# A change to a kernel

A Trainium2 kernel in raw Bass. Each change is traced through the code before it is run; then its result is given, and at the end why.

## The inputs

From the reference program:

~~~python
D_MODEL = 1024
BATCH = 1
SEQ = 256
DEPTH = 1
HEAD_DIM = 64
BRANCH_WIDTH = D_MODEL // 2
N_BRANCH = 3
CONV_WIDTH = BRANCH_WIDTH
CONV_K = 3
FOX_HEADS = BRANCH_WIDTH // HEAD_DIM
SWA_HEADS = BRANCH_WIDTH // HEAD_DIM
SWA_KV_HEADS = 2
SWA_GROUP = SWA_HEADS // SWA_KV_HEADS
WINDOW = 128
BLOCK = 128
N_BUCKETS = 32
MAX_DISTANCE = WINDOW
MEM_LEN = 256
X_HEADS = 4
X_HEAD_DIM = D_MODEL // X_HEADS
_FF_RAW = -(-8 * D_MODEL // 3)
D_FF = -(-_FF_RAW // 256) * 256
IN_COLS = (3 * CONV_WIDTH + 3 * FOX_HEADS * HEAD_DIM + FOX_HEADS
           + (SWA_HEADS + 2 * SWA_KV_HEADS) * HEAD_DIM + N_BRANCH * D_MODEL)
RMS_EPS = 1e-6
NEG_INF = -1e30
HG_HEADS = 8
HG_KEY_DIM = 128
HG_VAL_DIM = D_MODEL // HG_HEADS
HG_KEY = HG_HEADS * HG_KEY_DIM
HG_VAL = HG_HEADS * HG_VAL_DIM
HG_CHUNK = 64
SG_GROUPS = 8
SG_GROUP_DIM = 64
SG_WIDTH = SG_GROUPS * SG_GROUP_DIM
SG_CHUNK = 128
FFN_HIDDEN = ((8 * D_MODEL // 3 + 255) // 256) * 256
PLE_DIM = 256
EPS = 1e-6
def setup_inputs(seed=0):
    out = dict(first_inputs(seed))
    for name, value in second_inputs(seed + 1).items():
        if name != "x":
            out[name + "_2"] = value
    return out
def setup_inputs(seed=0):
    import zlib
    import numpy as np
    out = dict(_drawn_inputs(seed))
    spreads = {}
    factors = {'sink': 7.578,
     'xattn_norm_g': 4.187,
     'mem_norm_g': 2.726,
     'hg_norm_2': 2.713,
     'sg_ln_g_2': 2.677,
     'sg_ln_b_2': 5.68}
    for name, (base, spread) in spreads.items():
        noise = np.random.default_rng([zlib.crc32(name.encode()), seed]).standard_normal(out[name].shape)
        drawn = base * np.exp(spread * noise) if base else spread * noise
        out[name] = jnp.asarray(drawn.astype(out[name].dtype))
    for name, factor in factors.items():
        out[name] = (out[name] * factor).astype(out[name].dtype)
    return out
~~~

## The kernel

This version passes the check below. Parts that the changes do not touch are left out, as marked.

~~~python
import numpy as np
import concourse.bass as bass
from concourse import mybir
F32 = mybir.dt.float32
F32R = mybir.dt.float32r
U8 = mybir.dt.uint8
ALU = mybir.AluOpType
ACT = mybir.ActivationFunctionType
X_AXIS = mybir.AxisListType.X
P = 128
T = 256
EPS = 1e-6
# ... lines 13 to 27 left out
def constants():
# ... lines 29 to 43 left out
    small = np.zeros((32, 768), np.float32)
    small[:, 0:384] = (np.arange(32)[:, None] == bucket[None, :]) & inside[None, :]
    small[0:8, 384:768] = np.where(inside, 0.0, NEG)[None, :]
    return {"c_big": big, "c_masks": masks, "c_small": small}
class Signal:
    def __init__(self, nc, name):
        self.sem, self.n, self.at = nc.alloc_semaphore(name), 0, {}
        self.counted = False
    def up(self, what):
        self.n += 1
        assert self.at.get(what, self.n) == self.n, what
        self.at[what] = self.n
        return self.sem, 1
    def on(self, what):
        return self.sem, self.at[what] if self.counted else 1
# ... lines 59 to 61 left out
    def then_inc(self, *_):
        return self
# ... lines 64 to 68 left out
def build(nc, d, out):
    def at(name, shape, dt, kb):
        return nc.alloc_sbuf_tensor_at(name, shape, dt, offset=BASE + int(kb * KB))
# ... lines 72 to 74 left out
    def sem(name):
        return nc.alloc_semaphore(name)
# ... lines 77 to 91 left out
    X = at("xres", [P, 8, T], F32, 96)
# ... lines 93 to 115 left out
    YH = at("y_hi", [P, 12, T], F32R, 104)
    YL = at("y_lo", [P, 12, T], F32R, 116)
    bias = at("bias", [P, 8, 256], F32, 128)
    Lb = [at(f"lb{i}", [P, 384], F32, 136 + 1.5 * i) for i in range(3)]
    PT = [at(f"pt{i}", [P, 384], F32, kb) for i, kb in enumerate((140.5, 142, 203, 204.5))]
    small = at("small", [32, 768], F32, 120)
    bt = at("bt", [8, 384], F32, 124)
# ... lines 123 to 129 stand in the diff
    xL = [at(f"xl{i}", [P, 2, T], F32, 192 + 2 * i) for i in range(2)]
    xPT = [at(f"xpt{i}", [P, 2, T], F32, 196 + 2 * i) for i in range(2)]
    OX = (at("ox_hi", [P, 8, T], F32R, 104), at("ox_lo", [P, 8, T], F32R, 112))
    PR = pair("pr", 22, 104)
    silu = [at(f"silu{i}", [P, 2, T], F32, 148 + 2 * i) for i in range(4)]
    prod = [at(f"prod{i}", [P, 2, T], F32, 156 + 2 * i) for i in range(4)]
# ... lines 136 to 184 left out
    st = sc[:, 176:188]
    mv = sc[:, 188:192]
    var = sc[:, 96:98]
    banks = [nc.alloc_psum_tensor(f"ps{i}", [P, 1024], F32) for i in range(4)]
    Sb = [banks[2][:, 0:512], banks[2][:, 512:1024]]
# ... lines 190 to 195 stand in the diff
    def by_rows(s):
        return banks[s][:, :].rearrange("p (t n) -> p t n", t=2)
    ENDS = [(0, 0, 512), (1, 0, 256), (1, 256, 512)]
    def end_at(end):
        return (banks[0][:, 0:512], banks[0][:, 512:768], banks[2][:, 0:256])[end]
# ... lines 201 to 205 left out
        return mg[:, :, 512 * g:512 * g + 512]
    def rows4(R, nm=4):
        return R[:, :].unsqueeze(1).broadcast_to([P, nm, T])
    def g_col(name, k):
        return GC[:, G_AT[name] + k:G_AT[name] + k + 1]
# ... lines 211 to 217 stand in the diff
    def signal(name):
        signals.append(Signal(nc, name))
        return signals[-1]
    unit_done, half_done = signal("pe_unit"), signal("pe_half")
    pe_turn, pe_sum, pe_score, pe_val = (signal(f"pe_{n}") for n in ("turn", "sum", "score", "value"))
    hi_done, a_split, a_evac, a_stat, a_soft, a_mix = (signal(f"act_{n}") for n in (
        "hi", "split", "evac", "stat", "soft", "mix"))
    p_pad = signal("pool_pad")
    lo_done, v_split, v_evac, v_stat, v_soft, v_mix = (signal(f"dve_{n}") for n in (
# ... lines 227 to 345 left out
    def sync(e):
# ... lines 347 to 358 left out
        x_v = d["x"].rearrange("a (t p) n -> p (a t) n", p=P)
        m_v = d["mem"].rearrange("a (t p) n -> p (a t) n", p=P)
        e.dma_start(ident[:, :], d["c_big"][:, 0:128]).then_inc(s_id, 16)
        e.dma_start(x_tm[:, :, 0:256], x_v[:, :, 0:256]).then_inc(s_x[0], 16)
        fetch(0)
        e.dma_start(x_tm[:, :, 256:512], x_v[:, :, 256:512]).then_inc(s_x[1], 16)
        fetch(1)
        e.dma_start(x_tm[:, :, 512:1024], x_v[:, :, 512:1024]).then_inc(s_x[2], 16)
        e.dma_start(small[:, :], d["c_small"]).then_inc(s_small, 16)
# ... lines 368 to 390 left out
        e.wait_ge(s_scr, 16)
        for g in range(8):
            e.dma_start(bias[16 * g:16 * g + 16, :, :],
                        bass.AP(scratch, 127 - 16 * g, [[383, 16], [16 * 384, 8], [1, 256]])).then_inc(s_bias, 16)
        fetch_for("svf", "sq", "cc")
        e.dma_start(mk[:, :, :], d["c_masks"].rearrange("p (l n) -> p l n", l=5)).then_inc(s_mk, 16)
# ... lines 397 to 405 stand in the diff
            fetch_for_pair(e, fetch, "mo", k)
        fetch_for("mk0", "mk1", "xq0", "xq1", "mv0", "mv1")
        for k in range(2):
            fetch_for_pair(e, fetch, "xo", k)
        def gating_loads():
            e.wait_ge(*v_split.on(("ox", 3)))
# ... lines 412 to 431 left out
        e.wait_ge(*v_split.on(("ao", 1, 1)))
# ... lines 433 to 446 left out
    def tensor(e):
# ... lines 448 to 454 left out
        def unit(name, i, H, s, ready=None, free=None, K=8, nm=4, width=P, off=0):
# ... lines 456 to 463 left out
            if k0 + nk == K:
                tiles.sort()
            last_wait = None
            for at_, (m, kk) in enumerate(tiles):
# ... lines 468 to 471 left out
                for j, (a, b) in enumerate(((wh, hi_x), (wh, lo_x), (wl, hi_x))):
                    mm = e.matmul(ps[0:width, m * T:(m + 1) * T], a[:, kk, m * width:(m + 1) * width], b[:, off + k, :],
                                  start=k == 0 and j == 0 and m % 2 == 0, stop=k == K - 1 and j == 2,
# ... lines 475 to 477 left out
                elif k == K - 1 and m == 1:
                    mm.then_inc(*half_done.up((name, 0)))
        def piece(name, H, s, ready=None, free=None, K=8, last=False, middle=None, direct=(), early=None):
            last_wait = None
            for n, k0, nk in U[name]:
# ... lines 483 to 487 left out
                if last and k0 + nk == K:
                    tiles.sort()
                for m, kk in tiles:
# ... lines 491 to 496 left out
                    if early is not None and m == 1 and k == K - 4:
                        early()
                    c, at_ = slice(m * P, (m + 1) * P), 512 * m
                    if m in direct:
                        for j, (a, b) in enumerate(((wh, H[0]), (wh, H[1]), (wl, H[0]))):
                            mm = e.matmul(banks[s][:, at_:at_ + T], a[:, kk, c], b[:, k, :], start=k == 0 and j == 0,
                                          stop=k == K - 1 and j == 2, skip_group_check=True)
                    else:
                        e.matmul(banks[s][:, at_:at_ + 512], wh[:, kk, c], H[2][:, :, k, :], start=k == 0, stop=False,
                                 skip_group_check=True)
                        mm = e.matmul(banks[s][:, at_ + T:at_ + 512], wl[:, kk, c], H[0][:, k, :], start=False,
                                      stop=k == K - 1, skip_group_check=True)
                    if last and m == 0 and k == K - 1:
# ... lines 510 to 533 left out
        def both(names, H, ss, ready=None, frees=(None, None), between=None, K=8, **kw):
# ... lines 535 to 539 left out
        def unit_tm(name, i, H, s, free=None, ncol=512, K=8, off=0):
            n, k0, nk = U[name][i]
            wh, wl = weights(n)
            if free is not None:
                e.wait_ge(*free)
            arrived(n)
            for t in range(2):
                for kk in range(nk):
                    k = k0 + kk
                    for j, (a, b) in enumerate(((wh, H[0]), (wh, H[1]), (wl, H[0]))):
                        mm = e.matmul(banks[s][:, t * 512:t * 512 + ncol], b[:, off + k, t * P:(t + 1) * P],
                                      a[:, kk, 0:ncol], start=k == 0 and j == 0, stop=k == K - 1 and j == 2,
                                      skip_group_check=True)
            mm.then_inc(*unit_done.up(("unit", n)))
        def turn(name, src, s, g, free, ks=range(4)):
            if free is not None:
                e.wait_ge(*free)
            for k in ks:
                for t_ in range(2):
                    mm = e.transpose(banks[s][:, k * T + t_ * P:k * T + t_ * P + P],
                                     src[:, t_, (4 * g + k) * P:(4 * g + k + 1) * P], ident[:, :])
                if k % 2:
                    mm.then_inc(*pe_turn.up((name, g, k // 2)))
        def rows_of(name, s, free):
# ... lines 564 to 568 left out
            mm.then_inc(*pe_sum.up(f"rows {name}"))
# ... lines 570 to 630 left out
        e.transpose(banks[3][:, 512:528], g_tm[0:16, :], ident[0:16, 0:16]).then_inc(*pe_turn.up("gains a"))
        e.wait_ge(s_x[0], 16)
        turn("x", x_tm, 1, 0, None, (0, 1))
        keep_busy(4)
        def x_ready(k):
            return v_split.on(("x", k // 2))
# ... lines 637 to 639 left out
        for j, (a, b) in enumerate(((wh, HA[0]), (wh, HA[1]), (wl, HA[0]))):
            if j == 1:
                e.wait_ge(*v_split.on(("x", 0)))
            elif j == 2:
                e.wait_ge(*lo_done.on(n))
            for k in range(2):
                if j == 0 and k == 1:
                    e.wait_ge(s_x[1], 16)
                    turn("x", x_tm, 1, 0, None, (2, 3))
# ... lines 649 to 656 left out
        turn("x", x_tm, 2, 1, None)
        unit("fq", 1, HA, 0, x_ready)
        e.wait_ge(s_small, 16)
        e.wait_ge(s_rb, 16)
        e.matmul(banks[3][0:8, 0:384], relb, small[:, 0:384], start=True, stop=True).then_inc(*pe_sum.up("rel"))
        unit("fq", 2, HA, 0, x_ready)
        rows_of("x", 3, v_stat.on("bt"))
        unit("fq", 3, HA, 0, x_ready)
# ... lines 665 to 675 stand in the diff
        turn("mem", m_tm, 3, 1, v_split.on(("mem", 1)))
        for i, (n, k0, nk) in enumerate(U["svf"]):
            wh, wl = weights(n)
            if i == 0:
                e.wait_ge(*v_evac.on("fk"))
# ... lines 681 to 688 left out
        def scores(i):
# ... lines 690 to 695 left out
            if i == 0:
                e.wait_ge(*p_pad.on("heads"))
                e.wait_ge(*v_evac.on("fk"))
                e.wait_ge(*a_evac.on(("fv", 1)))
# ... lines 700 to 710 left out
            e.matmul(S[:, P:P + T], qq[:, P:T], kk_[:, 0:T], start=False, stop=True,
                     skip_group_check=True).then_inc(*pe_score.up(("attn", i)))
        def probs(i):
            L = Lb[i % 3]
            e.wait_ge(*v_soft.on(("p", i)))
            if i == 0:
                e.wait_ge(*v_stat.on(("rows", "mem")))
            if i >= 1:
                e.wait_ge(*a_soft.on(("pt", i - 1)))
            for j in range(3):
                mm = e.transpose(Tb[:, j * P:(j + 1) * P], L[:, j * P:(j + 1) * P], ident[:, :])
            mm.then_inc(*pe_turn.up(("attn", i)))
        def values(j):
            e.wait_ge(*a_soft.on(("pt", 4 * j + 3)))
            if j == 2:
                e.wait_ge(*a_evac.on("sv"))
            if j >= 1:
                e.wait_ge(*v_split.on(("y", j - 1)))
# ... lines 729 to 737 left out
            mm.then_inc(*pe_val.up(("attn", j)))
# ... lines 739 to 746 left out
        rows_of("mem", 3, v_split.on(("mem", 3)))
        e.wait_ge(*a_evac.on("sv"))
# ... lines 749 to 751 left out
        mm.then_inc(*pe_turn.up("sk"))
        unit("sq", 1, HA, 0)
        attention(1)
        linear("cc", HA, 1, None, a_evac.on("sv"), lambda i: attention(2 + i))
        linear("cu", HA, 0, None, v_evac.on("sq"), lambda i: attention(4 + i))
        gate_free = (v_evac.on("cc"), a_stat.on(("gate", 0)), v_evac.on("cb"), *(a_stat.on(("gate", g)) for g in (1, 2, 3)))
        for g in range(6):
            for i in range(2):
                unit_tm(f"gate{g}", i, HA, GATE_BANK[g], gate_free[g] if i == 0 else None)
                attention((6 if g == 0 else 8 + 2 * g) + i)
            if g == 0:
                linear("cb", HA, 0, None, v_evac.on("cu"), lambda i: attention(8 + i))
        Y = (YH, YL)
        e.wait_ge(*v_split.on("conv"))
        unit_tm("br00", 0, Y, 2, v_soft.on(("max", 15)), K=4)
        e.wait_ge(*v_split.on(("y", 1)))
# ... lines 768 to 781 stand in the diff
                turn("mg", mg, 3, 1, v_evac.on("br11"))
        both(("mo0", "mo1"), MG, (0, 1), lambda k: v_split.on(("mg", k // 4)),
             (v_evac.on("br10"), v_split.on(("mg", 0))), turn_merged)
        def h_ready(name):
            return lambda k: v_split.on((name, k // 2))
        def x_scores(h):
# ... lines 788 to 790 left out
            if h >= 2:
                e.wait_ge(*a_soft.on(("xexp", h - 2)))
# ... lines 793 to 797 left out
        def x_probs(h):
            e.wait_ge(*v_soft.on(("xp", h)))
            if h >= 1:
                e.wait_ge(*a_soft.on(("xpt", h - 1)))
# ... lines 802 to 805 left out
            mm.then_inc(*pe_turn.up(("cross", h)))
        def x_values(h):
            O = x_out(h)
            e.wait_ge(*a_soft.on(("xpt", h)))
            e.wait_ge(*a_evac.on((f"mv{h // 2}", 1)))
            if h == 2:
                e.wait_ge(*v_split.on(("ox", 0)))
# ... lines 813 to 816 left out
            mm.then_inc(*pe_val.up(("cross", h)))
        def ox_ready(k):
            return v_split.on(("ox", k // 2))
        linear("mk0", MN, 2, None, v_evac.on("br12"))
        linear("mk1", MN, 3, None, v_split.on(("mg", 1)))
# ... lines 822 to 829 left out
        unit_tm("mv0", 0, MN, 1, v_evac.on("xq0"))
# ... lines 831 to 834 left out
        unit_tm("mv0", 1, MN, 1)
        unit_tm("mv1", 0, MN, 0, v_evac.on("xq1"))
# ... lines 837 to 839 left out
        unit_tm("mv1", 1, MN, 0)
        x_probs(3)
        unit("xo0", 0, OX, 1, ox_ready, a_evac.on(("mv0", 1)))
        x_values(2)
        x_values(3)
        unit("xo1", 0, OX, 0, ox_ready, a_evac.on(("mv1", 1)))
        unit("xo0", 1, OX, 1, ox_ready)
        unit("xo1", 1, OX, 0, ox_ready)
        def ffn(b, ss, ready, free_of, sums_bank, sums_free, name):
            def norm_sums():
                column_sums(name, nsq, sums_bank, sums_free, v_stat.on(("fold", name)))
            for i in range(PIECES):
# ... lines 852 to 858 left out
                if b == "a" and i == 3:
# ... lines 860 to 863 left out
                    mm.then_inc(*pe_turn.up("ws"))
                if b == "a" and i == 0:
                    norm_sums()
        def free_a(i):
            if i == 0:
                return v_split.on(("ox", 3)), v_split.on(("ox", 3))
# ... lines 870 to 873 left out
        for i in range(4):
            free = (v_evac.on("ag9"), v_evac.on("au9"), v_stat.on(("ad", 0)), v_stat.on(("ad", 1)))[i]
            piece(f"ad{i}", PR, i % 2, (lambda k: v_split.on(("prod a", k // 2))) if i == 0 else None, free, K=22)
# ... lines 877 to 907 left out
        def mix_values(i):
# ... lines 909 to 912 left out
            e.wait_ge(*a_evac.on((f"zi{i}", 1)))
            e.wait_ge(*(a_evac.on(("zv", 1)) if i == 0 else v_evac.on("bo")))
            for j in range(2):
# ... lines 916 to 923 left out
                mm.then_inc(*pe_val.up(("mix", i, j)))
# ... lines 925 to 993 left out
        mm.then_inc(*pe_turn.up("p"))
# ... lines 995 to 1044 left out
        for i in range(2):
            e.wait_ge(*(a_stat.on(("ln", "post ffn")) if i == 0 else a_evac.on(("pp", 1))))
            for t_ in range(2):
                for k in range(4):
                    mm = e.transpose(banks[(1, 3)[i]][:, 512 * t_ + k * P:512 * t_ + (k + 1) * P],
                                     X[:, 4 * i + k, t_ * P:(t_ + 1) * P], ident[:, :])
            mm.then_inc(*pe_turn.up(("out", i)))
# ... lines 1052 to 1062 left out
    def scalar(e):
        def hi(n):
# ... lines 1065 to 1068 left out
            if n not in ring:
                e.wait_ge(*(v_stat.on(("merged2", 1, 1)) if n == U["ple0"][0][0] else v_split.on(("prod b", PIECES - 1))))
            elif ring.index(n) >= SPLIT:
                e.wait_ge(*unit_done.on(("unit", ring[ring.index(n) - SPLIT])))
            e.activation(h, r, ACT.Copy).then_inc(*hi_done.up(n))
        def hi_quarter(n, j):
# ... lines 1075 to 1079 left out
            mm = e.activation(h[:, c], r[:, c], ACT.Copy)
# ... lines 1081 to 1088 left out
        def scaled_hi(name, H_, g, src2, gain):
            for k in range(2):
                mm = e.activation(H_[0][:, 2 * g + k, :], src2(k), ACT.Copy, scale=gain(2 * g + k))
            mm.then_inc(*a_split.up((name, g)))
        def norm_hi(name, H_, gname, s, g, js=(0, 1)):
            for j in js:
                e.wait_ge(*pe_turn.on((name, g, j)))
                scaled_hi(name, H_, 2 * g + j, lambda k: banks[s][:, (2 * j + k) * T:(2 * j + k + 1) * T],
                          lambda c: g_col(gname, c))
        def rs_tm(name, src, col):
# ... lines 1099 to 1102 left out
            e.activation(sc[:, col:col + 2], sc[:, col:col + 2], ACT.Ln, bias=epsc,
                         scale=1.0 / 1024).then_inc(*a_stat.up(("ln", name)))
            e.wait_ge(*a_stat.on(("ln", name)))
            e.activation(sc[:, col:col + 2], sc[:, col:col + 2], ACT.Exp, bias=zero,
                         scale=-0.5).then_inc(*a_stat.up(("rs", name)))
        def evac_tm(name, s, dst, col=None):
            e.wait_ge(*whole(name))
            for t_ in range(2):
                e.activation(dst(t_), banks[s][:, t_ * 512:t_ * 512 + 512], ACT.Copy,
                             scale=1.0 if col is None else sc[:, col + t_:col + t_ + 1]).then_inc(*a_evac.up((name, t_)))
# ... lines 1113 to 1121 left out
        def inverse_root(name, R, src, ready, scale=1.0 / 1024, bias=epsc):
            e.wait_ge(*ready)
            e.activation(R, src, ACT.Ln, bias=bias, scale=scale).then_inc(*a_stat.up(("ln", name)))
            e.wait_ge(*a_stat.on(("ln", name)))
            e.activation(R, R, ACT.Exp, bias=zero, scale=-0.5).then_inc(*a_stat.up(("r", name)))
# ... lines 1127 to 1133 left out
        e.wait_ge(*pe_turn.on(("x", 0, 0)))
        e.activation(HA[0][:, 0, :], banks[1][:, 0:T], ACT.Copy, scale=g_col("mix_norm_g", 0)).then_inc(
            *a_split.up("first block"))
        e.wait_ge(*loaded[0])
        e.activation(h[:, 0:512], r[:, 0:512], ACT.Copy).then_inc(*a_split.up("first half"))
        e.activation(HA[0][:, 1, :], banks[1][:, T:2 * T], ACT.Copy, scale=g_col("mix_norm_g", 1)).then_inc(
            *a_split.up(("x", 0)))
        e.activation(h[:, 512:1024], r[:, 512:1024], ACT.Copy).then_inc(*hi_done.up(0))
        norm_hi("x", HA, "mix_norm_g", 1, 0, (1,))
        hi(1)
        norm_hi("x", HA, "mix_norm_g", 2, 1)
        hi(2)
# ... lines 1146 to 1151 stand in the diff
        hi(5)
# ... lines 1153 to 1158 stand in the diff
        e.wait_ge(*p_pad.on("heads"))
        for t_ in range(2):
            v_t = banks[2][:, t_ * 512:t_ * 512 + 512].rearrange("p (m u c) -> p m u c", u=2, c=64)
            for u in range(2):
                mm = e.activation(fv[u][:, t_, :, OWN[u]], v_t[:, :, u, :], ACT.Copy, scale=sc[:, 22 + t_:23 + t_])
            mm.then_inc(*a_evac.up(("fv", t_)))
        norm_hi("mem", MN, "mem_norm_g", 3, 1)
        hi(U["svf"][0][0] + 2)
        e.wait_ge(*pe_sum.on("rows x"))
# ... lines 1168 to 1173 stand in the diff
            for u in range(2):
                by_parity = banks[1][:, 512 * t_ + T:512 * t_ + T + 16].rearrange("p (w m u) -> p u w m", w=2, u=2)[:, u]
                e.activation(skf[:, t_, OTHER[u]].rearrange("p (w c) -> p w c", w=2)[:, :, 0:4], by_parity, ACT.Copy,
                             scale=r_t)
            for u in range(2):
                mm = e.activation(sv[u][:, t_, OWN[u]], banks[1][:, 512 * t_ + 64 * u:512 * t_ + 64 * u + 64], ACT.Copy,
                                  scale=r_t)
        mm.then_inc(*a_evac.up("sv"))
# ... lines 1182 to 1185 left out
        e.activation(cA[1][:, :], cA[1][:, :], ACT.Exp, bias=zero, scale=-1.0).then_inc(*a_stat.up("f exp"))
        e.wait_ge(*a_stat.on("f exp"))
        e.activation(cA[1][:, :], cA[1][:, :], ACT.Ln, bias=1.0).then_inc(*a_stat.up("f log"))
        def softmax(i):
# ... lines 1190 to 1192 left out
            if kind != "fox":
                e.activation(mx[:, 4:6], mx[:, 0:2], ACT.Exp, bias=sinkc[:, h:h + 1]).then_inc(*a_soft.up(("sink", i)))
            e.activation(L[:, 0:P], L[:, 0:P], ACT.Exp, bias=mx[:, 0:1], accum_out=mx[:, 2:3])
            e.activation(L[:, P:3 * P], L[:, P:3 * P], ACT.Exp, bias=mx[:, 1:2],
                         accum_out=mx[:, 3:4]).then_inc(*a_soft.up(("exp", i)))
        def gate(i):
# ... lines 1199 to 1202 left out
            for t_ in range(2):
                mm = e.activation(gates[:, i, t_, :], tokens(GATE_BANK[i])[:, t_, :], ACT.Tanh, bias=zero,
                                  scale=sc[:, 24 + t_:25 + t_])
            mm.then_inc(*a_stat.up(("gate", i)))
        def probs(i):
            e.wait_ge(*pe_turn.on(("attn", i)))
            if i >= 4:
                e.wait_ge(*pe_val.on(("attn", i // 4 - 1)))
            e.activation(PT[i % 4][:, :], Tb[:, 0:384], ACT.Copy).then_inc(*a_soft.up(("pt", i)))
        def y_hi(j):
            e.wait_ge(*pe_val.on(("attn", j)))
            e.activation(YH[:, 4 + 2 * j:6 + 2 * j, :], wide(Ob), ACT.Copy).then_inc(*a_split.up(("y", j)))
# ... lines 1215 to 1224 left out
        for u, a in ((1, 0), (0, 1)):
            r = QUERY_ROWS[u]
            mm = e.activation(fq[u][r, a:4, :], cumc[r, :].unsqueeze(1).broadcast_to([4, 4 - a, T]), ACT.Copy)
# ... lines 1228 to 1238 left out
        for i in range(1, 6):
            for k, (u, _, _) in enumerate(U[f"gate{i}"]):
# ... lines 1241 to 1243 left out
                if i == 2 and k == 0:
                    e.wait_ge(*v_stat.on("conv"))
                    e.activation(YH[:, 0:4, :], cc[:, :, :], ACT.Copy).then_inc(*a_split.up("conv"))
                attention(t)
                t += 1
        for g in range(2):
            if g == 0:
                hi_for("br00")
                gate(5)
# ... lines 1253 to 1263 stand in the diff
                *a_split.up(("mg", g)))
        def add_into(name, gain):
            for g in range(4):
                e.wait_ge(*v_evac.on((name, g)))
                scaled_hi(name, HA, g, lambda k: X[:, 2 * g + k, :], gain)
# ... lines 1269 to 1274 left out
        squares("xattn", X, nsq, lambda g: v_evac.on(("mo", g)))
# ... lines 1276 to 1279 left out
        def x_softmax(h):
# ... lines 1281 to 1283 left out
            for t_ in range(2):
                mm = e.activation(L[:, t_, :], S[:, t_ * T:(t_ + 1) * T], ACT.Exp, bias=mx[:, t_:t_ + 1],
                                  accum_out=mx[:, 2 + t_:3 + t_])
            mm.then_inc(*a_soft.up(("xexp", h)))
        def x_probs(h):
            e.wait_ge(*pe_turn.on(("cross", h)))
            if h >= 2:
                e.wait_ge(*pe_val.on(("cross", h - 2)))
            e.activation(xPT[h % 2][:, :, :], Tb, ACT.Copy).then_inc(*a_soft.up(("xpt", h)))
        def ox_hi(h):
            e.wait_ge(*pe_val.on(("cross", h)))
            e.activation(OX[0][:, 2 * h:2 * h + 2, :], wide(x_out(h)), ACT.Copy).then_inc(*a_split.up(("ox", h)))
# ... lines 1296 to 1320 left out
        def ple(i, s):
            e.wait_ge(*whole(f"ple{i}"))
            e.activation(pp[:, :, 512 * i:512 * i + 512], by_rows(s), ACT.Copy, scale=0.5).then_inc(*a_evac.up(("pp", i)))
        def ffn(b, name, ready, sums_bank, ss):
            def prod_hi(i):
                e.wait_ge(*v_stat.on((f"prod {b}", i)))
                e.activation(PR[0][:, 2 * i:2 * i + 2, :], prod[i % 4][:, :, :],
                             ACT.Copy).then_inc(*a_split.up((f"prod {b}", i)))
            for i in range(PIECES):
# ... lines 1330 to 1332 left out
                if i == 0 and b == "a":
                    squares(name, X, nsq, ready)
# ... lines 1335 to 1339 left out
                e.activation(silu[w][:, :, :], split_sums(ss[2 * (i % 2)])[1], ACT.Copy).then_inc(*a_evac.up(f"{b}g{i}"))
# ... lines 1341 to 1346 left out
                if i >= 4:
                    e.wait_ge(*v_split.on((f"prod {b}", i - 4)))
                e.activation(prod[w][:, :, :], split_sums(ss[2 * (i % 2) + 1])[1], ACT.Copy).then_inc(*a_evac.up(f"{b}u{i}"))
# ... lines 1350 to 1352 left out
        for g in range(4):
            hi_for(f"ad{g}")
            e.wait_ge(*v_stat.on(("ad", g)))
            scaled_hi("ad", HA, g, lambda k: X[:, 2 * g + k, :], lambda c: gg[:, c:c + 1])
            e.activation(nsq[:, 2 * g:2 * g + 2, :], X[:, 2 * g:2 * g + 2, :], ACT.Square).then_inc(
                *a_stat.up(("sq", "final", g)))
            for k in (2 * g, 2 * g + 1):
                mm = e.activation(npre[:, k, :], X[:, k, :], ACT.Square, scale=g_col("final_norm_g", k))
            mm.then_inc(*a_stat.up(("sq", "pre", g)))
        def mix_exps(i, n):
# ... lines 1363 to 1369 left out
            if h == 1:
                e.wait_ge(*v_mix.on(("in ready", i)))
                e.activation(klo, halves(kf[:, :, :], h)[0], ACT.Copy)
                e.activation(kup, halves(kb[:, :, :], h)[1], ACT.Copy).then_inc(*a_mix.up(("k1", i)))
            else:
                e.wait_ge(*v_mix.on(("xf", i, n - 1)))
                e.wait_ge(*pe_score.on(("mix", i, n - 2)))
                e.activation(klo, Xfl, ACT.Exp, bias=zero).then_inc(*a_mix.up(("klo", i, n)))
                e.wait_ge(*v_mix.on(("xb", i, n - 1)))
                e.activation(kup, Xbu, ACT.Exp, bias=zero).then_inc(*a_mix.up(("kup", i, n)))
                e.wait_ge(*v_mix.on(("pf", i, n - 1)))
            e.activation(qup, Pfu, ACT.Exp, bias=zero).then_inc(*a_mix.up(("qup", i, n)))
            if h > 1:
                e.wait_ge(*v_mix.on(("pb", i, n - 1)))
            e.activation(qlo, Pbl, ACT.Exp, bias=zero).then_inc(*a_mix.up(("qlo", i, n)))
        def mix_scores(i, n):
            h = LEVEL[n]
            if h == 0:
# ... lines 1388 to 1390 left out
                e.activation(An[:, :, :], blocks_of(Sb[0], 32), ACT.Copy).then_inc(*a_mix.up(("am", i, n)))
            elif h == 64:
                e.wait_ge(*pe_score.on(("mix", i, n)))
                if i == 1:
                    e.wait_ge(*pe_val.on(("mix", 0, 1)))
# ... lines 1396 to 1398 left out
            elif h == 128:
                for w in range(2):
# ... lines 1401 to 1403 left out
                    e.activation(dst, src, ACT.Copy).then_inc(*a_mix.up(("am", i, n, w)))
        prs = [slice(0, 2), slice(2, 4)]
        B_ = [banks[3][:, 0:512], banks[3][:, 512:1024]]
        def mix_norm(i):
            for j in range(2):
                e.wait_ge(*pe_val.on(("mix", i, j)))
                e.activation(ho[:, prs[j], :], B_[j], ACT.Copy).then_inc(*a_mix.up(("ho", i, j)))
                e.wait_ge(*a_mix.on(("ho", i, j)))
                e.activation(hs[:, prs[j], :], ho[:, prs[j], :], ACT.Square).then_inc(*a_mix.up(("hs", i, j)))
        def mix_out(i):
            for j in range(2):
                e.wait_ge(*pe_sum.on(("mix", i, j)))
                e.activation(hr[:, prs[j], :], B_[j], ACT.Ln, bias=eps4, scale=1.0 / 128).then_inc(*a_mix.up(("ln", i, j)))
# ... lines 1417 to 1419 left out
            for j in range(2):
                k0 = 4 * i + 2 * j
                e.wait_ge(*v_mix.on(("ho", i, j)))
                e.activation(AO[0][:, k0:k0 + 2, :], ho[:, prs[j], :], ACT.Copy, scale=0.5).then_inc(*a_split.up(("ao", i, j)))
        def half_sigmoids(i, j):
# ... lines 1425 to 1431 left out
            e.activation(k_[:, :, :], z_, ACT.Sigmoid, bias=zero, scale=-1.0).then_inc(*a_mix.up(("sig k", i, j)))
            e.activation(g_[:, :, :], z_, ACT.Sigmoid, bias=zero).then_inc(*a_mix.up(("sig", i, j)))
# ... lines 1434 to 1440 left out
        def half_logs(i, j):
# ... lines 1442 to 1444 left out
            e.activation(l_[:, :, :], l_[:, :, :], ACT.Ln, bias=zero, scale=2.0 ** 63).then_inc(*a_mix.up(("logs", i, j)))
            e.activation(x_[:, :, :], x_[:, :, :], ACT.Ln, bias=zero).then_inc(*a_mix.up(("log k", i, j)))
        def tanh_q(i):
            e.wait_ge(*whole(f"hq{i}"))
            e.activation(q_t[:, :, :], wide(banks[1 - i][:, :]), ACT.Tanh, bias=zero, scale=0.5).then_inc(
                *a_mix.up(("tanh q", i)))
        def h2_hi(g):
            e.wait_ge(*whole("fb0") if g >= 2 else unit_done.on(("unit", U["fb0"][0][0])))
            e.wait_ge(*v_stat.on(("h2", g)))
            e.activation(HA[0][:, 2 * g:2 * g + 2, :], h2[:, 2 * g:2 * g + 2, :], ACT.Copy).then_inc(*a_split.up(("h2", g)))
# ... lines 1455 to 1487 left out
        for t_ in range(2):
            e.activation(zv[:, t_, :], banks[3][:, t_ * 512:(t_ + 1) * 512], ACT.Gelu).then_inc(*a_evac.up(("zv", t_)))
        e.wait_ge(*whole("zu"))
        e.activation(zu[:, :, :], wide(banks[0][:, :]), ACT.Gelu).then_inc(*a_evac.up("zu"))
# ... lines 1492 to 1496 left out
        def tanh_zg(i):
# ... lines 1498 to 1500 left out
            e.activation(zt[:, :, :], wide(banks[1][:, :]), ACT.Tanh, bias=zero, scale=0.5).then_inc(
# ... lines 1502 to 1513 left out
        e.activation(var, var, ACT.Ln, bias=epsc).then_inc(*a_stat.up("zv ln"))
        e.wait_ge(*a_stat.on("zv ln"))
        e.activation(var, var, ACT.Exp, bias=zero, scale=-0.5).then_inc(*a_stat.up("zv r"))
# ... lines 1517 to 1532 left out
        e.activation(BO[0][:, :, :], bo[:, :, :], ACT.Copy).then_inc(*a_split.up("bo"))
        tanh_zg(1)
        def tanh_gate(name, gi, s):
            e.wait_ge(*whole(name))
            e.activation(gi, wide(banks[s][:, :]), ACT.Tanh, bias=zero, scale=0.5).then_inc(*a_stat.up(("tanh", name)))
        for i in range(2):
            for k, (u, _, _) in enumerate(U[f"gb{i}"]):
                slot(u, 1, 1 + 2 * i + k)
            e.wait_ge(*(v_split.on("bo") if i == 0 else v_mix.on(("zg", 1))))
# ... lines 1542 to 1567 left out
        def evac_pieces(name, square_name, piece, ss, before, late, direct):
# ... lines 1569 to 1572 left out
            for g in range(3):
# ... lines 1574 to 1577 left out
                e.activation(mix[:, 2 * g:2 * g + 2, :], split_sums(ss[g])[1], ACT.Copy).then_inc(*a_evac.up((name, g)))
# ... lines 1579 to 1585 left out
            for m in range(2):
# ... lines 1587 to 1590 left out
                else:
                    e.activation(mix[:, 6 + m, :], split_sums(ss[3])[1][:, m, :], ACT.Copy).then_inc(
                        *a_evac.up((name, 3, m)))
                    square(6 + m, 1)
        def wo_before(g):
# ... lines 1596 to 1599 left out
            if g == 1:
                e.wait_ge(*pe_turn.on("p"))
                e.activation(PL[0][:, :, :], wide(banks[0][:, 0:512]), ACT.Copy).then_inc(*a_split.up("p"))
# ... lines 1603 to 1612 left out
        def add_normed(name, split_name, s, gain, next_unit, square_name=None):
            inverse_root(name, Rm[:, :], banks[s][:, 0:T], pe_sum.on(("sums", name)))
            for k in range(8):
                e.wait_ge(*v_stat.on((split_name, k)))
                e.activation(HA[0][:, k, :], X[:, k, :], ACT.Copy, scale=gain(k)).then_inc(*a_split.up((split_name, k)))
                if k % 2 == 0:
                    hi_quarter(next_unit, k // 2)
                elif square_name is not None:
                    e.activation(nsq[:, k - 1:k + 1, :], X[:, k - 1:k + 1, :], ACT.Square).then_inc(
# ... lines 1622 to 1631 left out
        e.activation(tg[0][:, :, :], by_rows(2), ACT.Tanh, bias=zero, scale=0.5).then_inc(*a_stat.up(("tg", 0)))
        for end, (t_, a, b) in enumerate(ENDS):
            e.wait_ge(*(half_done.on(("pg1", end)) if end < 2 else whole("pg1")))
            e.activation(tg[1][:, t_, a:b], end_at(end), ACT.Tanh, bias=zero, scale=0.5).then_inc(*a_stat.up(("tg", 1, end)))
# ... lines 1636 to 1639 left out
    def vector(e):
# ... lines 1641 to 1650 left out
        def scaled_lo(name, H_, g, src2, gain):
# ... lines 1652 to 1655 left out
            mm.then_inc(*v_split.up((name, g)))
# ... lines 1657 to 1660 left out
        def split_lo(what, hi, lo_, src, scale=1.0):
            e.wait_ge(*a_split.on(what))
            if scale == 1.0:
                e.tensor_tensor(lo_, src, hi.bitcast(F32), ALU.subtract).then_inc(*v_split.up(what))
            else:
                e.scalar_tensor_tensor(out=lo_, in0=src, scalar=scale, in1=hi.bitcast(F32), op0=ALU.mult,
                                       op1=ALU.subtract).then_inc(*v_split.up(what))
# ... lines 1668 to 1672 left out
        def rows_of(name, R, s):
            e.wait_ge(*pe_sum.on(f"rows {name}"))
            e.tensor_copy(R[:, :], banks[s][:, 0:T]).then_inc(*v_stat.up(("rows", name)))
# ... lines 1676 to 1702 left out
        e.wait_ge(*pe_turn.on("gains a"))
# ... lines 1704 to 1711 left out
        e.tensor_tensor(bt[:, :], banks[3][0:8, 0:384], small[0:8, 384:768], ALU.add).then_inc(*v_stat.up("bt"))
# ... lines 1713 to 1718 left out
        e.wait_ge(*v_stat.on(("rows", "x")))
        evac_heads("fq", 0, fq, 0.125)
        e.wait_ge(*pe_turn.on("gains b"))
# ... lines 1722 to 1741 left out
        e.wait_ge(*pe_turn.on("sk"))
# ... lines 1743 to 1752 left out
        def softmax(i, meanwhile=None):
# ... lines 1754 to 1759 left out
            else:
                m0, m1 = bias[:, h, P:T], bias[:, h, 0:T]
                e.wait_ge(s_bias, 16 * 8)
                e.wait_ge(s_sink, 16)
            if i >= 3:
                e.wait_ge(*pe_turn.on(("attn", i - 3)))
            e.wait_ge(*pe_score.on(("attn", i)))
# ... lines 1767 to 1777 left out
            e.wait_ge(*a_soft.on(("exp", i)))
# ... lines 1779 to 1806 left out
        def square_rows():
            e.wait_ge(*pe_turn.on("sk"))
# ... lines 1809 to 1844 left out
        def conv_rows():
            e.wait_ge(*v_evac.on("cb"))
            e.tensor_tensor(cc[:, :, :], cc[:, :, :], rows4(Rw), ALU.mult).then_inc(*v_stat.up("conv"))
        def conv_lo():
            split_lo("conv", YH[:, 0:4, :], YL[:, 0:4, :], cc[:, :, :])
# ... lines 1850 to 1874 left out
        def add_half(name, linear, s, i, gain, between=None):
            for j in range(2):
                r = X[:, 4 * i + 2 * j:4 * i + 2 * j + 2, :]
                e.wait_ge(*half(linear, j))
                e.tensor_tensor(r, wide(banks[s][:, 512 * j:512 * j + 512]), r, ALU.add).then_inc(
                    *v_evac.up((name, 2 * i + j)))
            if between is not None:
                lo(between)
            for g in (2 * i, 2 * i + 1):
                e.wait_ge(*v_evac.on((name, g)))
                scaled_lo(name, HA, g, lambda k: X[:, 2 * g + k, :], gain)
# ... lines 1886 to 1892 stand in the diff
        lo_for("mk0")
        fold("xattn", nsq)
        evac("mk0", 2, xK[:, 0:4, :], Rm)
        lo_for("mk1")
        evac("mk1", 3, xK[:, 4:8, :], Rm)
        lo(U["xq0"][0][0] + 2)
# ... lines 1899 to 1908 left out
        def x_scale(h):
            L, mx = xL[h % 2], sc[:, 64 + 8 * (h % 2):72 + 8 * (h % 2)]
            e.wait_ge(*a_soft.on(("xexp", h)))
# ... lines 1912 to 1941 left out
        def ffn(b, name, ss):
            def prod_lo(i):
                split_lo((f"prod {b}", i), PR[0][:, 2 * i:2 * i + 2, :], PR[1][:, 2 * i:2 * i + 2, :], prod[i % 4][:, :, :])
            for i in range(PIECES):
# ... lines 1946 to 1948 left out
                if b == "a" and i == 4:
                    e.wait_ge(*pe_turn.on("ws"))
# ... lines 1951 to 1955 left out
                e.wait_ge(*a_evac.on(f"{b}g{i}"))
# ... lines 1957 to 1964 left out
                e.wait_ge(*a_evac.on(f"{b}u{i}"))
# ... lines 1966 to 1985 left out
        for g in range(4):
# ... lines 1987 to 1989 left out
            x_, (one, two) = X[:, 2 * g:2 * g + 2, :], split_sums(g % 2)
# ... lines 1991 to 1995 left out
            scaled_lo("ad", HA, g, lambda k: X[:, 2 * g + k, :], lambda c: gg[:, c:c + 1])
# ... lines 1997 to 2064 left out
        def mix_scores(i, n):
            if LEVEL[n] == 32:
                e.wait_ge(*mix_taken(i, n - 1))
                if i == 1:
                    e.wait_ge(*pe_val.on(("mix", 0, 1)))
# ... lines 2070 to 2133 left out
        for t_ in range(2):
            e.wait_ge(*a_evac.on(("zv", t_)))
# ... lines 2136 to 2165 left out
        e.wait_ge(*a_evac.on("zu"))
# ... lines 2167 to 2219 left out
        def add_pieces(name, square_name, piece, ss, before, late, direct):
# ... lines 2221 to 2226 left out
            for g in range(3):
                before(g)
                m_ = mix[:, 2 * g:2 * g + 2, :]
                e.wait_ge(*a_evac.on((name, g)))
# ... lines 2231 to 2239 left out
            for m in range(2):
# ... lines 2241 to 2244 left out
                else:
                    e.wait_ge(*a_evac.on((name, 3, m)))
# ... lines 2247 to 2254 left out
        def wo_before(g):
# ... lines 2256 to 2258 left out
            elif g == 1:
                split_lo("p", PL[0][:, :, :], PL[1][:, :, :], wide(banks[0][:, 0:512]))
                x_normed(range(4, 8)).then_inc(*v_stat.up("x2"))
# ... lines 2262 to 2271 left out
        def add_normed(name, split_name, gname, gain):
# ... lines 2273 to 2276 left out
            if name == "post mix":
                e.wait_ge(*v_stat.on("x2"))
            def added(k):
                e.wait_ge(*v_stat.on(("nh", name, k)))
                e.tensor_tensor(X[:, k, :], X[:, k, :], nh[:, k, :], ALU.add).then_inc(*v_stat.up((split_name, k)))
# ... lines 2282 to 2284 left out
            for k in range(8):
# ... lines 2286 to 2290 left out
                e.scalar_tensor_tensor(out=HA[1][:, k, :], in0=X[:, k, :], scalar=gain(k), in1=HA[0][:, k, :].bitcast(F32),
                                       op0=ALU.mult, op1=ALU.subtract).then_inc(*v_split.up((split_name, k)))
# ... lines 2293 to 2300 left out
        for i in range(2):
            c = slice(512 * i, 512 * i + 512)
            e.wait_ge(*pe_turn.on(("out", i)))
            e.wait_ge(*a_evac.on(("pp", i)))
# ... lines 2305 to 2332 left out
    for engine in (sync, tensor, scalar, vector, pool):
# ... lines 2334 to 2373 left out
~~~

## The check

Each version is built for the chip and then run in the instruction-level simulator with its race detector on. The run must end, and the outputs must be finite and agree with the reference within bounds. A version can fail by a data race, a semaphore race, a deadlock, NaN or inf, wrong values, a read of memory that it has not written, or a refusal by the build. The simulator fills memory that was never written with NaN and refuses most reads of bytes that still belong to an earlier tile.

## Change 1, to the kernel above

~~~diff
--- before.py
+++ after.py
@@ -123,7 +123,6 @@
     mg = at("mg", [P, 2, 1024], F32, 184)
     mt = at("mt", [P, 2, 512], F32, 192)
     MG = (at("mg_hi", [P, 8, T], F32R, 128), at("mg_lo", [P, 8, T], F32R, 136))
-    x_tm2 = at("x_tm2", [P, 2, 1024], F32, 196)
     nsq = at("nsq", [P, 8, T], F32, 164)
     nh = at("nh", [P, 8, T], F32, 174)
     xq = at("xq", [P, 8, T], F32, 184)
@@ -190,6 +189,7 @@
     Tb, Ob = banks[3][:, 0:512], banks[3][:, 512:1024]
     scratch = nc.dram_tensor("rel_rows", [8, 16, 384], F32)
     scr = scratch.ap()
+    x_kept = nc.dram_tensor("x_columns", [P, 8 * T], F32).ap().rearrange("p (k t) -> p k t", k=8)
     def split_sums(s):
         two = banks[s][:, :].rearrange("p (m u t) -> p m u t", u=2, t=T)
         return two[:, :, 0, :], two[:, :, 1, :]
@@ -211,7 +211,7 @@
     s_id, s_m, s_x = sem("ld_ident"), [sem("ld_mem0"), sem("ld_mem1")], [sem(f"ld_x{i}") for i in range(3)]
     s_g0, s_g, s_rb, s_m3, s_sink, s_fb, s_mk = (sem(f"ld_{n}") for n in (
         "gain0", "gain", "relb", "m3", "sink", "fbias", "masks"))
-    s_small, s_scr, s_bias, s_x2 = (sem(f"ld_{n}") for n in ("small", "rows", "bias", "x_again"))
+    s_small, s_scr, s_bias, s_x2, s_kept = (sem(f"ld_{n}") for n in ("small", "rows", "bias", "x_again", "x_kept"))
     s_ws, s_bsb, s_lng, s_lnb, s_p, s_out = (sem(f"ld_{n}") for n in ("ws", "bsb", "lng", "lnb", "p", "out"))
     s_raw = [sem(f"ld_raw{i}") for i in range(RAW)]
     signals = []
@@ -397,9 +397,8 @@
         fetch_for("cu", "gate0", "cb")
         for i in range(1, 6):
             fetch_for(f"gate{i}")
-        e.wait_ge(*pe_val.on(("attn", 3)))
-        e.wait_ge(*v_split.on(("y", 3)))
-        e.dma_start(x_tm2[:, :, :], x_v).then_inc(s_x2, 16)
+        e.wait_ge(*v_split.on("conv"))
+        e.dma_start(X[:, :, :], x_kept).then_inc(s_x2, 16)
         for g in range(2):
             fetch_for(f"br{g}0", f"br{g}1", f"br{g}2")
         for k in range(2):
@@ -665,11 +664,13 @@
         e.wait_ge(s_g, 16 * 11)
         e.wait_ge(*v_stat.on("gains a"))
         e.transpose(banks[3][:, 512:512 + G_N], g_tm[0:G_N, :], ident[0:G_N, 0:G_N]).then_inc(*pe_turn.up("gains b"))
+        e.wait_ge(*a_evac.on(("x", 0)))
         unit_in_two("fk", HA, 1, v_split.on(("x", 1)))
         unit("fk", 1, HA, 1)
         e.wait_ge(s_m[0], 16)
         e.wait_ge(*v_stat.on(("rows", "x")))
         turn("mem", m_tm, 3, 0, v_stat.on("gains b"))
+        e.wait_ge(*a_evac.on(("x", 1)))
         unit_tm("fv", 0, HA, 2, v_split.on(("x", 3)))
         unit_tm("fv", 1, HA, 2)
         e.wait_ge(s_m[1], 16)
@@ -768,14 +769,11 @@
         unit_tm("br01", 0, Y, 0, a_stat.on(("gate", 4)), K=4, off=4)
         e.wait_ge(*v_split.on(("y", 3)))
         unit_tm("br02", 0, Y, 1, a_stat.on(("gate", 5)), K=4, off=8)
-        e.wait_ge(s_x2, 16)
-        turn("x2", x_tm2, 3, 0, a_soft.on(("pt", 15)))
-        turn("x2", x_tm2, 2, 1, v_evac.on("br00"))
         unit_tm("br10", 0, Y, 0, v_evac.on("br01"), K=4)
         e.wait_ge(*v_stat.on(("merged", 0)))
         turn("mg", mg, 1, 0, v_evac.on("br02"))
-        unit_tm("br11", 0, Y, 3, a_evac.on(("x2", 0)), K=4, off=4)
-        unit_tm("br12", 0, Y, 2, a_evac.on(("x2", 1)), K=4, off=8)
+        unit_tm("br11", 0, Y, 3, a_soft.on(("pt", 15)), K=4, off=4)
+        unit_tm("br12", 0, Y, 2, v_evac.on("br00"), K=4, off=8)
         def turn_merged(at_):
             if at_ == 0:
                 e.wait_ge(*v_stat.on(("merged", 1)))
@@ -1146,6 +1144,8 @@
         e.wait_ge(*v_stat.on("constants"))
         rs_tm("x", x_tm, 22)
         hi(3)
+        for g in range(2):
+            e.activation(X[:, 4 * g:4 * g + 4, :], banks[1 + g][:, :], ACT.Copy).then_inc(*a_evac.up(("x", g)))
         hi(4)
         e.wait_ge(*v_stat.on("bt"))
         e.dma_start(scr, bt[:, :].unsqueeze(1).broadcast_to([8, 16, 384])).then_inc(s_scr, 16)
@@ -1153,6 +1153,8 @@
         e.wait_ge(*v_stat.on("lb zero"))
         e.activation(lbm, lbm, ACT.Exp, bias=zero).then_inc(*a_stat.up("lb"))
         hi_for("fk")
+        e.wait_ge(*a_evac.on(("x", 1)))
+        e.dma_start(x_kept, X[:, :, :]).then_inc(s_kept, 16)
         norm_hi("mem", MN, "mem_norm_g", 3, 0)
         hi_for("fv")
         e.wait_ge(*whole("fv"))
@@ -1168,6 +1170,7 @@
         rs_tm("mem", m_tm, 20)
         hi(U["svf"][1][0] + 2)
         e.wait_ge(*whole("svf"))
+        e.wait_ge(s_kept, 16)
         for t_ in range(2):
             r_t = sc[:, 22 + t_:23 + t_]
             e.activation(skt[:, t_, :], banks[1][:, 512 * t_ + P:512 * t_ + T], ACT.Copy, scale=r_t)
@@ -1253,11 +1256,7 @@
                 hi_for("br01", "br02", "br10")
             else:
                 hi_for("br11", "br12")
-            if g == 0:
-                for j in range(2):
-                    e.wait_ge(*pe_turn.on(("x2", j, 1)))
-                    e.activation(X[:, 4 * j:4 * j + 4, :], banks[(3, 2)[j]][:, :], ACT.Copy).then_inc(*a_evac.up(("x2", j)))
-            else:
+            if g == 1:
                 hi(U["mo0"][1][0])
             e.wait_ge(*pe_turn.on(("mg", g, 1)))
             e.activation(MG[0][:, 4 * g:4 * g + 4, :], wide(banks[(1, 3)[g]][:, :]), ACT.Copy, scale=0.5).then_inc(
@@ -1886,7 +1885,7 @@
         lo(U["mo1"][1][0])
         lo(U["mk0"][0][0])
         lo(U["mk0"][1][0])
-        e.wait_ge(*a_evac.on(("x2", 1)))
+        e.wait_ge(s_x2, 16)
         add_half("mo", "mo0", 0, 0, lambda c: g_col("xattn_norm_g", c))
         add_half("mo", "mo1", 1, 1, lambda c: g_col("xattn_norm_g", c))
         e.wait_ge(*v_stat.on(("rows", "mem")))
~~~

### Trace

1. The hunks in order.
 - `x_tm2` (196 to 204 KB) is deleted.
 - A DRAM tensor `x_kept`, viewed as [128, 8, 256], is added.
 - Semaphore `s_kept` is added.
 - Sync drops its waits for `pe_val` ("attn", 3) and `v_split` ("y", 3), waits for `v_split` "conv", and reloads `X` from `x_kept` on `s_x2`.
 - Tensor gains waits for `a_evac` ("x", 0) before `fk` in `banks[1]` and ("x", 1) before `fv` in `banks[2]`.
 - Tensor loses the `s_x2` wait and both `x2` turns. `br11` and `br12` get new free waits on `banks[3]` and `banks[2]`.
 - Scalar copies `banks[1]` and `banks[2]` into `X` after `hi(3)`, issues the store to `x_kept` after `hi_for("fk")`, waits for `s_kept` before the `sv` evacuations, and loses the late copies.
 - Vector waits for `s_x2` instead of `a_evac` ("x2", 1).

2. Is the data in `X` the same as before? `turn("x", x_tm, 1, 0, ...)` puts feature blocks 0 to 3 at columns 256k of `banks[1]`, in two calls (0, 1) and (2, 3). `turn("x", x_tm, 2, 1, None)` puts blocks 4 to 7 in `banks[2]`. The new loop at g = 0 copies `banks[1]`, 1024 fp32, to `X[:, 0:4, :]`, and at g = 1 `banks[2]` to `X[:, 4:8, :]`. The old turns read the same `x_v` and landed g = 0 in bank tensor 3 and g = 1 in 2. The copies carry no gain; the gain goes only into `HA`. Values agree.

3. Are the source banks complete when scalar reads them? Earlier on the same queue `norm_hi("x", HA, ..., 1, 0, (1,))` waits for ("x", 0, 1), and `norm_hi("x", HA, ..., 2, 1)` waits for ("x", 1, 0) and ("x", 1, 1). The queue also waited for ("x", 0, 0). All eight blocks are covered.

4. Who next overwrites those banks? `fk` starts in `banks[1]` only after `a_evac` ("x", 0), placed before `unit_in_two`. `fv` starts in `banks[2]` only after ("x", 1). Between them, `fq` uses tensor 0, and relb, rows, gains and mem use tensor 3. Neither copied tensor is touched too early. The retained `v_split` waits ("x", 1) and ("x", 3) still protect the vector readers.

5. Could the two new tensor waits close a cycle? Scalar reaches the copies after `hi(2)`, `v_stat` "constants", `rs_tm("x")` and `hi(3)`. Raw unit 3 is the fourth `fq` unit, which tensor itself consumes before `fk`, so `hi(3)` cannot require `fk`. The copies precede scalar's wait for "bt". No printed cycle exists.

6. Could the copies collide with vector reads of the same banks? `scaled_lo` follows each `a_split`, and no printed scalar wait for `v_split` ("x", 3) precedes the copy of `banks[2]`. Both accesses are reads, so data order is not at stake. The Trainium skill's PSUM page warns that ScalarE and VectorE reads in one bank and quadrant collide on silicon. In time, scalar first runs `hi(2)`, the whole of `rs_tm` and `hi(3)`, while vector has short splits pending. Lines of the vector side are left out, so this remains a modest exposure to a bank check.

7. Does the store read finished bytes? `e.wait_ge(*a_evac.on(("x", 1)))` stands before `e.dma_start(x_kept, X[:, :, :])`. Scalar executes the copies in order and this wait is for the later count, so both are complete. The DMA is issued from scalar, a plain fp32 copy, legal for HWDGE, with 128 partitions and contiguous 8 KiB rows. Source and target each hold 128 × 2048 elements.

8. Can the reload read DRAM before the store lands? Scalar waits for `s_kept` at 16 before the `sv` evacuations, and only later raises `a_split` "conv". Vector's `split_lo("conv", ...)` waits for that and raises `v_split` "conv", which sync awaits. The Trainium skill's DMA page says the full increment of 16 is what shows that data has landed. The chain covers the store.

9. Who owns 96 to 104 KB between store and reload? `X` has 8 × 256 × 4 = 8192 bytes there. The tenants' allocations are left out. The `s_kept` wait stands before the writes of `skt`, `skf` and `sv`. `linear("cc", HA, 1, None, a_evac.on("sv"), ...)` also starts after it, so the evacuation of `cc` follows the store too. A tenant written from either point is safe against the store's read.

10. Is "conv" late enough for those tenants' last reads? The `conv` split reads `cc` on scalar and vector, so a convolution tenant is finished. Scalar's half happens at gate 2, unit 0, while later attention steps, `values(3)` among them, are still to come. If `sv` lay in this region, the reload would race with its reads by tensor. The removed waits for `pe_val` ("attn", 3) and ("y", 3) also shielded `x_tm2`, since `PT[2]` at 203 to 204.5 KB overlaps its last KiB; that need is gone with the buffer. The printed lines do not place `sv` in 96 to 104, so the question stays open without a shown failure.

11. Does the reload stall sync? It waits for a signal raised by gate 2's stage. The gate fetches 1 to 5 are issued ahead of it, and `br00` follows it. Gate 2's work, which raises the signal, does not need `br00`; `hi_for("br00")` comes at the later g = 0 loop. No cycle is printed.

12. Are the late banks free? `br11` writes tensor 3 after `a_soft` ("pt", 15), the last read of `Tb`; `Ob`'s last read is covered by `e.wait_ge(*v_split.on(("y", 3)))` before `br02`, with `y_hi` ahead of that split. `br12` writes tensor 2 after `v_evac` "br00", the wait that the deleted second turn used. Both close.

13. Does every reader of the reloaded `X` wait? `add_half` on vector follows `e.wait_ge(s_x2, 16)`, and `s_x2` has one increment of 16. Scalar's `squares("xattn", ...)` waits for `v_evac` ("mo", g), after vector's write. No deleted `x2` signal has a printed consumer left.

14. The riskiest access is the reload of `X` into shared space; `v_split` "conv" closes it if the tenants belong to the convolution or to earlier work. Second is the double read of banks 1 and 2. No fault is certain from the printed lines, and every bank, DRAM and semaphore chain closes. The forecast is a pass, with a data race as the main alternative.

Verdict before the run: it passes the check (chance of passing: 66 in 100).

### Result

The version failed with a data race.

~~~text
PsumBankConflict: PSUM bank conflict (core 0): Activation READ(ps1) and the earlier DVE READ(ps1) both use PSUM bank 3, partitions 0-31, and nothing orders them: the earlier instruction is DVE instruction #11 and engine Activation is only synchronized with DVE instructions through #9.
Prior Instruction I-9574 : DVE TensorScalarPtr out=[dt.float32r@ha_58_set+2816:[[4096, 128], [1, 256]]] in=[dt.float32@ps1_set+768:[[1024, 128], [1, 256]], dt.float32@gc_59_set+11:[[128, 128], [1, 1]], dt.float32@ha_58_set+768:[[4096, 128], [1, 256]]] op0=AluOpType.mult reverse0=False op1=AluOpType.subtract reverse1=False apply_transpose=False is_tensor_scalar_addr=False is_scalar_tensor_tensor=True is_tensor_tensor_scan=False negate_second_output=False  update:S[dve_split]++1
Current Instruction I-8140 : ACT Activation out=[dt.float32@xres_67_set:[[2048, 128], [1, 1024]]] in=[dt.float32@ps1_set:[[1024, 128], [1, 1024]], 0, 1, 0] func=ActivationFunctionType.Copy  update:S[act_evac]++1
~~~

## Trying a fix

Step 6 found this exposure: the Activation copy reads all of `ps1`, while DVE instruction #11 reads its columns 768 to 1023; Activation is synchronized only through #9. Scalar needs `v_split` ("x", 1) before copying `banks[1]` and ("x", 3) before copying `banks[2]`.

~~~diff
--- before.py
+++ after.py
@@ -1146,4 +1146,5 @@
         hi(3)
         for g in range(2):
+            e.wait_ge(*v_split.on(("x", 2 * g + 1)))
             e.activation(X[:, 4 * g:4 * g + 4, :], banks[1 + g][:, :], ACT.Copy).then_inc(*a_evac.up(("x", g)))
         hi(4)
~~~

Each wait puts the last low-part read of a bank tensor before its copy, and tensor already holds back `fk` and `fv` until the copies end. The splits need scalar's work before `hi(3)`, so a cycle is unlikely, though vector's left-out order could wait for `hi(4)` first. The larger risk is hidden behind this fault: left-out tenants of 96 to 104 KB may still be in use at the early copies or at the reload. Chance of passing: 70 in 100.

The patched version passed the check.

The run confirms that the two waits remove the reported conflict, and that neither they nor the early copies and the reload of `X` cause a failure in the check; the patched version was not run on a chip. The patch cures the fault. Each copy can no longer overlap vector's splits from its own bank tensor; the copy of `banks[1]` may still overlap the splits from `banks[2]`. The wait for ("x", 3) was not tested alone, so its need is not proven.

## Why change 1 failed

The Trainium skill's PSUM page gives the rule: ScalarE and VectorE reads of one bank and quadrant need an order. It measured such pairs raising `PSUM_COLLISION` with mostly wrong data; how often these reads would overlap on a chip is not run. Before the change, no printed scalar line read an `x` turn in these banks again after releasing vector through `a_split`; its copies into `X` read the later `x2` turns.

The trace in hindsight. Step 6 stood at the right place and let it go. It wrote "Both accesses are reads, so data order is not at stake" and relied on elapsed time: "vector has short splits pending". Time spent in `hi(2)`, `rs_tm` and `hi(3)` is not an order. The step cited the PSUM page's collision rule, yet called the result "a modest exposure".

The printed code was enough to suspect the fault, though not to settle it. The wait inside `scaled_lo` is left out, but its sibling `split_lo` shows `e.wait_ge(*a_split.on(what))` on vector, an order from scalar to vector only. Parts of `hi` and `rs_tm` are left out too, so it is the message that rules out an indirect order. Step 6 also named a missing wait only for `banks[2]`; the reported pair is in `banks[1]`.

Step 4's `v_split` waits are on the tensor queue and hold back tensor's overwrites, not scalar's reads. Step 14's "every bank, DRAM and semaphore chain closes" is therefore false, though it did rank a data race as the main alternative. Step 10's question about the reload is not a fault that the patched version's run shows, and that version keeps the reload.

To carry over. When a change makes ScalarE read a PSUM bank again after VectorE was released to read it, look for an order, direct or through other waits, between VectorE's read and the second read. Accesses of two engines to one bank and quadrant need an order, a read against a read included.
